# A change to a kernel

A Trainium2 kernel in raw Bass. Each change is traced through the code before it is run; then its result is given, and at the end why.

## The inputs

From the reference program:

~~~python
D_MODEL = 1024
BATCH = 1
SEQ = 512
DEPTH = 2
CHUNK = 64
EPS = 1e-6
PLE_DIM = 256
D_FF = 2816
FFN_RES = 0.5
N_EVEN = (DEPTH + 1) // 2
N_ODD = DEPTH // 2
GLA_HEADS = 4
GLA_V = D_MODEL // 2
GLA_DV = GLA_V // GLA_HEADS
GLA_QK = GLA_V // 2
GLA_DK = GLA_QK // GLA_HEADS
GLA_RANK = 16
GLA_GATE_TEMP = 16.0
LRU_WIDTH = D_MODEL // 2
LRU_BLOCKS = 8
LRU_BW = LRU_WIDTH // LRU_BLOCKS
CONV_W = 4
LRU_C = 8.0
MIX0_SPLITS = [int(c) for c in np.cumsum([GLA_QK, GLA_QK, GLA_V, GLA_V, GLA_RANK, LRU_WIDTH])]
MIX0_COLS = 2 * GLA_QK + 2 * GLA_V + GLA_RANK + 2 * LRU_WIDTH
MIX0_OUT = GLA_V + LRU_WIDTH
HG_DK = 128
HG_HEADS = D_MODEL // HG_DK
HG_DV = 128
HG_K = HG_HEADS * HG_DK
HG_V = HG_HEADS * HG_DV
MIX1_SPLITS = [HG_K, 2 * HG_K, 2 * HG_K + HG_V]
MIX1_COLS = 2 * HG_K + 2 * HG_V
MLA_HEADS = 8
QK_NOPE_DIM = 64
QK_ROPE_DIM = 32
V_HEAD_DIM = 64
Q_LORA_RANK = 256
KV_LORA_RANK = 128
QK_HEAD_DIM = QK_NOPE_DIM + QK_ROPE_DIM
D_ATTN = MLA_HEADS * V_HEAD_DIM
def setup_inputs(seed=0):
    out = dict(first_inputs(seed))
    for name, value in second_inputs(seed + 1).items():
        if name != "x":
            out[name + "_2"] = value
    return out
def setup_inputs(seed=0):
    import zlib
    import numpy as np
    out = dict(_drawn_inputs(seed))
    spreads = {}
    factors = {'ple_norm': 4.833,
     'gla_gate_bias': 3.187,
     'gla_head_norm': 2.734,
     'lru_conv_b': 2.976,
     'lru_ba': 8.0,
     'lru_bx': 8.0,
     'hgrn_lb_logits': 8.0,
     'hgrn_head_norm': 2.746,
     'norm2_w_2': 2.731,
     'b_ada_2': 3.376,
     'q_a_norm_w_2': 8.0,
     'kv_a_norm_w_2': 8.0,
     'q_nope_norm_w_2': 8.0,
     'q_pe_norm_w_2': 8.0,
     'k_nope_norm_w_2': 8.0,
     'k_pe_norm_w_2': 8.0,
     'conv_b_2': 8.0,
     'd_skip_2': 3.068,
     'ssd_norm_w_2': 4.032}
    for name, (base, spread) in spreads.items():
        noise = np.random.default_rng([zlib.crc32(name.encode()), seed]).standard_normal(out[name].shape)
        drawn = base * np.exp(spread * noise) if base else spread * noise
        out[name] = __import__('jax').numpy.asarray(drawn.astype(out[name].dtype))
    for name, factor in factors.items():
        out[name] = (out[name] * factor).astype(out[name].dtype)
    return out
~~~

## The kernel

This version passes the check below. Parts that the changes do not touch are left out, as marked.

~~~python
import numpy as np
from contextlib import ExitStack
import concourse.bass as bass
from concourse import mybir
F32 = mybir.dt.float32
F32R = mybir.dt.float32r
I32 = mybir.dt.int32
ALU = mybir.AluOpType
ACT = mybir.ActivationFunctionType
AX = mybir.AxisListType
MUL, ADD, SUB, MAX, MIN = ALU.mult, ALU.add, ALU.subtract, ALU.max, ALU.min
D, S, NF, FT, EPS = 1024, 512, 2816, 22, 1e-6
# ... lines 13 to 25 left out
        assert key in self.value, key
class Issued:
    def __init__(self, engine, inst):
        self.engine, self.inst = engine, inst
    def then_inc(self, sig, key, by=1):
        sig.count(key, by)
        self.engine.prev = (sig, key)
        if self.inst is not None:
            self.inst.then_inc(sig.sem, by)
class Engine:
    def __init__(self, e):
        self.e, self.seen, self.prev, self.side = e, {}, None, []
    def wait_ge(self, sig, key):
        if self.e is None:
            return
        v = sig.value[key]
        if self.seen.get(sig.sem.name, 0) < v:
            self.seen[sig.sem.name] = v
            self.e.wait_ge(sig.sem, v)
# ... lines 45 to 49 left out
    def dma(self, dst, src):
        return self.issue(lambda e: e.dma_start(dst, src))
# ... lines 52 to 62 left out
    def f(self, out, in_, func, **kw):
        return self.issue(lambda e: e.activation(out, in_, func, **kw))
class Vector(Engine):
# ... lines 66 to 71 left out
    def stt(self, out, a, s, b, op0, op1):
        return self.issue(lambda e: e.scalar_tensor_tensor(out=out, in0=a, scalar=s, in1=b, op0=op0, op1=op1))
    def copy(self, out, a):
        return self.issue(lambda e: e.tensor_copy(out, a))
# ... lines 76 to 88 left out
class Tensor(Engine):
    def mm(self, out, l, r, start=True, stop=True):
        return self.issue(lambda e: e.matmul(out, l, r, start=start, stop=stop, skip_group_check=True))
    def tr(self, out, in_, ident):
        return self.issue(lambda e: e.transpose(out, in_, ident))
# ... lines 94 to 104 left out
STAGES = [("ffn", 0, 0), ("mix0",), ("ffn", 0, 1), ("ple", 0), ("ffn", 1, 0), ("mix1",), ("ffn", 1, 1),
# ... lines 106 to 117 left out
def build(nc, I, out):
    with ExitStack() as ctx:
# ... lines 120 to 141 left out
        identr, _ = sb("ident", [128, 128], F32R)
        ident = identr[:, :].bitcast(F32)
# ... lines 144 to 148 left out
        R, _ = sb("R", [128, S])
# ... lines 150 to 184 left out
        vec_in, misc_in, stored = [signal(f"vec_in{i}") for i in range(3)], signal("misc_in"), signal("stored")
        used = signal("weights_used")
        formed = signal("pe_formed")
        hi_split, lo_split, ada_summed = signal("hi_split"), signal("lo_split"), signal("ada_summed")
        emptied = [Emptied(ctx.enter_context(nc.semaphore(f"emptied{i}"))) for i in range(8)]
        hi_part, squared, curved = signal("hi_part"), signal("squared"), signal("curved")
        lo_part, x_new, summed, worked = signal("lo_part"), signal("x_new"), signal("summed"), signal("worked")
# ... lines 192 to 203 left out
        def wide(key, name, W, c0, n, first=0, k0=0, kt=8):
# ... lines 205 to 335 left out
        for name, key in (("q_nope", 'q_nope_norm_w_2'), ("k_nope", 'k_nope_norm_w_2')):
            vec(name, 2, n=2, pieces=[((0, 2, 0, 64), I[key]), ((0, 2, 64, 128), I[key])])
        for name, key in (("dt_bias", 'dt_bias_2'), ("a_log", 'a_log_2'), ("d_skip", 'd_skip_2')):
            vec(name, 2, n=2, pieces=[((0, 2, 32, 40), I[key])])
        def vectors(queue, tile):
            for i, (t, dst, src) in enumerate(vec_moves):
                if t == tile:
                    last = i == 0 or all(m[0] != tile for m in vec_moves[i + 1:]) and tile != 1
                    queue.dma(dst, src).then_inc(vec_in[0 if i == 0 else 1 if tile == 0 else 2], "all" if last else ("part", i), 16)
# ... lines 345 to 356 left out
        od = out[0].rearrange("(b p) d -> p b d", p=128)
# ... lines 358 to 364 left out
            def take(self, key, hold=False, freed=None):
                while self.turn % 8 in self.held:
                    self.turn += 1
                b = self.turn % 8
                self.turn += 1
                bank_of[key] = b
                if b in self.kept:
                    self.pe.wait_ge(*self.kept[b])
                if freed is None:
                    emptied[b].expect(key)
                self.kept[b] = freed or (emptied[b], key)
                if hold:
                    self.held.add(b)
                return psum[b]
            def drop(self, key):
                self.held.discard(bank_of[key])
        def ps(key):
            return psum[bank_of.get(key, 0)]
        def left(key):
            return emptied[bank_of.get(key, 0)]
        def left_of(key):
            return (left(key), key)
        def pe_program(e):
# ... lines 388 to 390 left out
            def step(g):
                if g in ada_due:
# ... lines 393 to 396 left out
                    pe.tr(b[:, 128:256], adab[:, 128:256], ident[:, :]).then_inc(formed, ("ada", i))
# ... lines 398 to 406 left out
            def freed(s, name):
                if name[0] == "out":
                    return (x_new, (s, name[1]))
                if s[0] == "ffn2" and name[0] == "w3":
                    return (worked, (s, "gv", name[1]))
            def begin(s, names, ah, al, key, ks=range(8)):
                bs = []
                for k in ks:
                    a_h, a_l = tile(ah, k), tile(al, k)
                    for i, n in enumerate(names):
# ... lines 417 to 424 left out
                        done = pe.three(b[:, :], hi[:, k, :], lo[:, k, :], a_h, a_l, k == ks[0], k == ks[-1])
                        if k == ks[-1]:
# ... lines 427 to 443 left out
            def by_token(s, name, first, key, w=512):
                bs = [banks.take((s, name, "tok", first, t), True) for t in range(4)]
                for q in range(4):
# ... lines 447 to 449 left out
                    for t, b in enumerate(bs):
                        r = slice(128 * t, 128 * t + 128)
# ... lines 452 to 461 left out
            def means(key, src, last=None):
                b = banks.take(key)
                n = len(src) - 1
                for k in range(4):
                    for i, a in enumerate(src):
                        done = pe.mm(b[:, k:k + 1], a[:, 128 * k:128 * k + 128], last if i and last is not None else ones[:, 0:1], i == 0, i == n)
                done.then_inc(formed, key)
            def along(key, v, hold=False):
                b = banks.take(key, hold)
                for k in range(4):
                    done = pe.tr(b[:, 128 * k:128 * k + 128], v[:, k:k + 1].to_broadcast([128, 128]), ident[:, :])
                done.then_inc(formed, key)
            def token_means(s):
                if s[0] in DEFERRED:
                    b = banks.take(("tm", s))
                    pe.wait_ge(summed, (s, 7))
                    for k in range(4):
                        done = pe.tr(b[:, 128 * k:128 * k + 128], acc[:, 128 * k:128 * k + 128], ident[:, :])
# ... lines 480 to 484 left out
            def entered(s):
                bs = [banks.take((s, "T", "tok", 0, t), True) for t in range(4)]
                row = banks.take((s, "row"), True)
                for q in range(4):
# ... lines 489 to 491 left out
                    for t, b in enumerate(bs):
                        r = slice(128 * t, 128 * t + 128)
# ... lines 494 to 509 left out
            def opened(s, names):
# ... lines 511 to 516 left out
                for k in range(8):
# ... lines 518 to 530 left out
                    if k == 3:
                        b = banks.take((s, "c"))
                        pe.wait_ge(worked, (s, "shift"))
                        pe.tr(b[:, 0:128], adab[:, 0:128], ident[:, :])
                        pe.tr(b[:, 128:256], adab[:, 128:256], ident[:, :]).then_inc(formed, (s, "c"))
            def enter(s):
                if s is None or s[0] == "final":
                    return
                names = FIRST[s[0]]
                if s[0] in DEFERRED:
                    if s[0] == "ple":
                        praw = ar[:, 24:26, :].rearrange("p a n -> p (a n)").rearrange("p (b c) -> p b c", b=4)
                        pe.wait_ge(misc_in, (s, "in"))
                        for c in range(2):
                            b = banks.take((s, "pt", c), freed=(lo_part, (s, "p", c)))
                            for j in range(4):
                                done = pe.tr(b[:, 128 * j:128 * j + 128], praw[:, j, 128 * c:128 * c + 128], ident[:, :])
                            done.then_inc(formed, (s, "pt", c))
                    begin(s, names[:2], hh, hl, (s, "h"))
                    if s == STAGES[0]:
# ... lines 551 to 564 left out
                        if at == (0, 2):
                            token_means(s)
                        if at == (1, 1):
                            pe.wait_ge(pooled, ("rtok", s))
                            along(("al", s), rtok)
                else:
                    opened(s, names)
            def output():
                for t in range(8):
                    while t not in shown:
# ... lines 575 to 585 stand in the diff
                    for w in ("w1", "w3"):
                        for a in range(2):
                            product(s, (w, 2 * j + a), hh, hl, (s, "h"))
                if nxt is None:
                    chain = pe.beside(output())
                for m in range(4):
                    bs = [banks.take((s, "o", 2 * m + a), hold=True, freed=(x_new, (s, 2 * m + a))) for a in range(2)]
                    for k0, kt in ((0, 8), (8, 8), (16, 6)):
                        for a in range(2):
# ... lines 595 to 605 left out
                            if k0 == 16 and nxt is None:
                                shown.append(2 * m + a)
                enter(nxt)
                if nxt is None:
# ... lines 610 to 616 left out
            def ple(s, nxt):
# ... lines 618 to 620 left out
                def project(t):
# ... lines 622 to 624 left out
                    for k in range(2):
                        operand((s, "p"), k)
                        r = slice(128 * t, 128 * t + 128)
# ... lines 628 to 649 left out
            def mix0(s, nxt):
# ... lines 651 to 659 left out
                def decay():
# ... lines 661 to 667 left out
                    for t in range(2):
                        b = banks.take((s, "kt", t))
                        pe.wait_ge(worked, (s, "kd"))
                        for k in range(4):
                            done = pe.tr(b[:, 128 * k:128 * k + 128], A(18 + t)[:, 128 * k:128 * k + 128], ident[:, :])
# ... lines 673 to 688 left out
                def states(j):
# ... lines 690 to 692 left out
                    for i in range(2):
                        for h, b in enumerate(bs):
                            r = slice(64 * h, 64 * h + 64)
# ... lines 696 to 698 left out
                def frames(j):
# ... lines 700 to 702 left out
                    for i in range(2):
                        for d in range(4 * j, 4 * j + 4):
                            h0 = 64 * (d % 2)
                            c = 256 * (d // 2 % 2) + 128 * i
                            for q, b in enumerate(bs):
                                r = slice(64 * q, 64 * q + 64)
# ... lines 709 to 712 left out
                def turn(hd):
                    b = banks.take((s, "tt", hd))
                    pe.wait_ge(*left_of((s, "o", 1, 1)))
                    for k in range(4):
                        done = pe.tr(b[:, 128 * k:128 * k + 128], A(22 + k)[:, 128 * hd:128 * hd + 128], ident[:, :])
# ... lines 718 to 1087 left out
            def constants():
# ... lines 1089 to 1091 left out
                pe.tr(b[:, 0:128], V[:, 0, :], ident[:, :])
                pe.tr(b[:, 128:256], V[:, 1, :], ident[:, :])
                pe.tr(b[:, 256:384], V[:, 2, :], ident[:, :]).then_inc(formed, "vt12")
# ... lines 1095 to 1105 left out
            pe.wait_ge(curved, "ident")
            pe.wait_ge(pooled, "consts")
            for _ in range(4):
                pe.mm(bs[0][:, 0:128], ident[:, :], ones[:, :])
            for k in range(4):
                pe.wait_ge(x_in[k], "all")
                for t, b in enumerate(bs):
                    done = pe.tr(b[:, 128 * k:128 * k + 128], xs_in[:, k, 128 * t:128 * t + 128], ident[:, :])
# ... lines 1114 to 1118 left out
            pe.tr(b[:, 0:32], V[0:32, 0, :], ident[0:32, 0:32]).then_inc(formed, "vt0")
            b = banks.take("awake", freed=arrived(1))
            for _ in range(14):
                pe.mm(b[:, 0:128], ident[:, :], ones[:, :])
            con = constants()
            enter(STAGES[0])
            pe.beside(con)
            for i, s in enumerate(STAGES):
# ... lines 1127 to 1129 left out
        def act_program(e):
# ... lines 1131 to 1134 left out
            def step(g):
                while at[0] < len(mms) and at[0] <= g + 2:
# ... lines 1137 to 1142 left out
                    act.f(hi, src, ACT.Copy).then_inc(hi_split, i)
# ... lines 1144 to 1157 left out
            def square(s, t):
                act.wait_ge(*((x_new, (BEFORE[s], t)) if s in BEFORE else arrived(t)))
# ... lines 1160 to 1170 left out
            def norm_tile(s, t):
                name, i = {"ffn": lambda: ("ffn_norm", 16 * s[1] + 8 * s[2]), "mix0": lambda: ("mix_norm", 0),
                           "mix1": lambda: ("mix_norm", 8), "ple": lambda: ("ple_norm", 8 * s[1])}[s[0]]()
                act.wait_ge(*((x_new, (BEFORE[s], t)) if s in BEFORE else arrived(t)))
                if BEFORE.get(s, ("",))[0] == "ple":
                    act.wait_ge(used, G_of[(BEFORE[s], "gate", 7)])
                act.f(hh[:, t, :], x[:, t, :], ACT.Copy, scale=col(name, i + t)).then_inc(hi_part, (s, "h", t))
            def gained(nxt, t):
                s = normed_by(nxt)
                act.wait_ge(x_new, (BEFORE[nxt], t))
# ... lines 1181 to 1183 left out
                act.f(hh[:, t, :], x[:, t, :], ACT.Copy, scale=G[:, t:t + 1]).then_inc(hi_part, (s, "h0", t))
            def after(nxt, t):
                if nxt is None:
# ... lines 1187 to 1190 left out
                elif t < 7:
# ... lines 1192 to 1196 left out
            def squares(nxt, t):
                if nxt is None:
                    return
                square(nxt, t)
            def modulated(s, sh, t):
                bufs = [T1[0], T1[1], T3[0], T3[1]]
# ... lines 1203 to 1209 left out
                act.f(hh[:, t, :], bufs[t % 4][:, :], ACT.Identity, bias=mod[:, o + t:o + t + 1]).then_inc(hi_part, (s, "h", t))
# ... lines 1211 to 1218 left out
            def enter(s):
                if s is None or s[0] == "final":
                    return
                names = FIRST[s[0]]
                if s[0] in DEFERRED:
                    begin(s, names[:2])
                    if s == STAGES[0]:
# ... lines 1226 to 1229 left out
                    if s[0] == "ple":
# ... lines 1231 to 1234 left out
                        for c in range(4):
                            r = slice(512 * c, 512 * c + 512)
                            act.f(wh4[:, r], wraw[:, r], ACT.Copy).then_inc(hi_part, (s, "pw", c))
                        for c in range(2):
                            act.wait_ge(formed, (s, "pt", c))
                            act.f(ch[:, c, :], ps((s, "pt", c))[:, :], ACT.Copy).then_inc(hi_part, (s, "p", c))
# ... lines 1241 to 1243 left out
                    act.f(R[:, :], ps(("al", s))[:, :], ACT.Copy).then_inc(left(("al", s)), ("al", s))
# ... lines 1245 to 1248 left out
                begin(s, names)
                for t in range(8):
                    if t == 5:
                        step(G_of[(s, "w1", 1)])
                    modulated(s, 3, t)
                act.f(R[:, :], ps(("al", s))[:, :], ACT.Copy).then_inc(left(("al", s)), ("al", s))
            def output():
                bufs = [T1[0], T1[1], T3[0], T3[1], sq[0], sq[1], acc, R]
                for t in range(8):
                    while t not in shown:
# ... lines 1259 to 1265 stand in the diff
            def ffn(s, nxt):
                for j in range(11):
                    for a in range(2):
                        t = 2 * j + a
                        product(s, "w1", t)
                        if s[0] == "ffn":
                            act.wait_ge(*left_of((s, "w1", t)))
                            act.f(T1[a][:, :], T1[a][:, :], ACT.Silu).then_inc(curved, (s, "g", t))
                        elif j == 0:
                            act.wait_ge(*left_of((s, "w1", t)))
# ... lines 1276 to 1281 left out
                    for a in range(2):
# ... lines 1283 to 1285 left out
                        act.f(uh[:, t, :], T3[a][:, :], ACT.Copy).then_inc(hi_part, (s, "u", t))
                if nxt is None:
                    chain = act.beside(output())
                for m in range(4):
                    for k0 in (0, 8, 16):
                        for a in range(2):
                            step(G_of[(s, "w2", k0, 2 * m + a)])
                            act.advance()
                            if k0 == 16:
                                after(nxt, 2 * m + a)
                                if nxt is None:
                                    shown.append(2 * m + a)
                enter(nxt)
                if nxt is None:
# ... lines 1300 to 1326 left out
            def final(s, nxt):
                entered(nxt)
                act.wait_ge(formed, ("al", s))
                act.f(R[:, :], ps(("al", s))[:, :], ACT.Copy).then_inc(left(("al", s)), ("al", s))
            def part(key, src, dst):
                act.f(dst, src, ACT.Copy).then_inc(hi_part, key)
            def mix0(s, nxt):
                Gc = sm[:, 0:16].rearrange("p (j c) -> p j c", j=2)
                kdt = A(8, 2).rearrange("p a n -> p (a n)").rearrange("p (b n) -> p b n", b=4)
                bufs = [T1[0], T1[1], T3[0], T3[1]]
                for n in (("lr", 0), ("k", 0), ("k", 1)):
                    product(s, *n)
                def decay():
# ... lines 1340 to 1359 left out
                    for t in range(2):
                        act.wait_ge(formed, (s, "kt", t))
                        act.f(kdt[:, :, 128 * t:128 * t + 128], ps((s, "kt", t))[:, :].rearrange("p (b n) -> p b n", b=4),
                              ACT.Copy).then_inc(left((s, "kt", t)), (s, "kt", t))
# ... lines 1364 to 1366 left out
                def lru():
# ... lines 1368 to 1374 left out
                    def decays(t0):
# ... lines 1376 to 1380 left out
                        for t in (t0, t0 + 1):
                            act.wait_ge(curved, (s, "a", t))
                            act.f(A(30 + t), A(30 + t), ACT.Tanh, scale=clam[:, t:t + 1]).then_inc(curved, (s, "th", t))
                            act.f(bufs[t][:, :], A(ga[t]), ACT.Square).then_inc(curved, (s, "a2", t))
# ... lines 1385 to 1527 left out
            def mix2(s, nxt):
# ... lines 1529 to 1535 left out
                def convolved(t):
# ... lines 1537 to 1540 left out
                    act.f(T3[t % 2][:, :], ps((s, "xb", t))[:, :], ACT.Copy).then_inc(left((s, "xb", t)), (s, "xb", t))
                act.wait_ge(formed, (s, "row"))
                act.f(A(12)[:, 0:424], ps((s, "row"))[:, 0:424], ACT.Copy).then_inc(left((s, "row")), (s, "row"))
# ... lines 1544 to 1546 left out
                for c in (2, 0, 1):
                    act.wait_ge(formed, (s, "tt", c))
                    scale = col("q_a", 2 * l + c) if c < 2 else col("kv_a", l)
                    act.f(ch[:, c, :], ps((s, "tt", c))[:, :], ACT.Copy, scale=scale).then_inc(hi_part, (s, "a", c))
# ... lines 1551 to 1560 left out
                for k in range(4):
# ... lines 1562 to 1566 left out
                    act.f(vt[:, k, :], ps((s, "v", k))[:, :], ACT.Copy, scale=rv[:, k:k + 1]).then_inc(left((s, "v", k)), (s, "v", k))
# ... lines 1568 to 1580 left out
                def gate(t):
# ... lines 1582 to 1584 left out
                    act.f(A(24 + t), ps((s, "z", t))[:, :], ACT.Copy).then_inc(left((s, "z", t)), (s, "z", t))
                step(G_of[(s, "qu", 0)])
                for k in range(4):
# ... lines 1588 to 1591 left out
                    act.f(Qt[:, k, 0:384], ps((s, "qu", 0, k))[:, 0:384], ACT.Copy).then_inc(left((s, "qu", 0, k)), (s, "qu", 0, k))
# ... lines 1593 to 1602 left out
                act.f(T1[1][64:96, :], ps((s, "kpe"))[64:96, :], ACT.Copy).then_inc(curved, (s, "kpe"))
                act.f(A(11)[64:96, :], ps((s, "kpe"))[64:96, :], ACT.Copy).then_inc(left((s, "kpe")), (s, "kpe"))
# ... lines 1605 to 1610 left out
                def heads_turned(hd):
# ... lines 1612 to 1615 left out
                    act.f(T1[1][0:64, :], ps(key)[0:64, :], ACT.Copy, scale=kq[0:64, :]).then_inc(curved, key)
                    act.f(A(11)[0:64, :], ps(key)[64:128, :], ACT.Copy, scale=kq[64:128, :]).then_inc(left(key), key)
# ... lines 1618 to 1631 left out
                def turn(hd):
                    for k in (0, 1, 2):
# ... lines 1634 to 1637 left out
                        act.f(PT(hd, k), ps(key)[:, 0:256 if k == 2 else 512], ACT.Copy).then_inc(left(key), key)
                def values(j):
                    key = (s, "val", j)
                    act.wait_ge(formed, key)
                    act.f(Kt[:, :, 128 * j:128 * j + 128], ps(key)[:, :].rearrange(tok4, b=4), ACT.Copy).then_inc(left(key), key)
                def mixed(k):
                    if k < 3:
                        act.wait_ge(formed, (s, "qt", 7))
                        act.f(mixed_h[k].rearrange(tok4, b=4), Kt[:, :, 128 * k:128 * k + 128], ACT.Copy).then_inc(hi_part, (s, "c", k))
# ... lines 1647 to 1653 left out
                def states():
# ... lines 1655 to 1662 left out
                    def turned(t):
                        act.wait_ge(formed, (s, "xt", t))
                        act.f(Bt[t - 4], ps((s, "xt", t))[:, :], ACT.Copy).then_inc(left((s, "xt", t)), (s, "xt", t))
# ... lines 1666 to 1689 left out
                    act.f(hl[:, 6, :], A(43), ACT.Copy).then_inc(hi_part, (s, "ad"))
# ... lines 1691 to 1748 left out
            def constants():
# ... lines 1750 to 1773 left out
                act.f(turns[:, 0, :, :], angle, ACT.Sin, scale=0.5).then_inc(curved, "half")
# ... lines 1775 to 1777 left out
            act.wait_ge(pooled, "ident")
            act.f(identr[:, :], ident0, ACT.Copy).then_inc(curved, "ident")
# ... lines 1780 to 1782 left out
            act.f(above[:, :], above0, ACT.Copy).then_inc(curved, "above")
            def copied(t):
                act.wait_ge(formed, ("xin", t))
                act.f(x[:, t, :], ps(("xin", t))[:, :], ACT.Copy).then_inc(curved, ("xin", t))
            def split(g, half):
                hi, _, src, key = slices(g, half)
                act.wait_ge(*((raw_in[0], 0) if half else (first_in, "all")))
                act.f(hi, src, ACT.Copy).then_inc(hi_split, key)
# ... lines 1791 to 1816 left out
        def dve_program(e):
# ... lines 1818 to 1820 left out
            def shifted(g, some=None):
# ... lines 1822 to 1826 left out
                for t in rows:
                    k = first + t
                    shift = mod[:, 48 * s[1] + o + k:48 * s[1] + o + k + 1]
                    if k == 0:
# ... lines 1831 to 1833 left out
                        elif s[1]:
                            dve.wait_ge(formed, (("ffn2", 0), "c"))
                        dve.ts(adab[:, 0:w], src[:, t, 0:w], shift, MUL).then_inc(worked, (s, "shift", 0))
                    else:
                        dve.own()
                        dve.stt(adab[:, 0:w], src[:, t, 0:w], shift, adab[:, 0:w], MUL,
                                ADD).then_inc(worked, (s, "shift", k) if k < 7 else (s, "shift"))
            def step(g):
# ... lines 1842 to 1848 left out
                while at[0] < len(order):
# ... lines 1850 to 1857 left out
                    else:
# ... lines 1859 to 1865 left out
                        for t in range(1, 8):
                            dve.own()
                            dve.stt(adab[:, 0:256], src[:, t, :], c_act[:, t:t + 1], adab[:, 0:256], MUL,
# ... lines 1869 to 1883 left out
            def add_square(s, t):
# ... lines 1885 to 1887 left out
                if s[0] == "final":
# ... lines 1889 to 1891 left out
                    dve.stt(T1[0][:, :], sq[t % 2][:, :], f2[:, t:t + 1], T1[0][:, :], MUL, ADD).then_inc(summed, (s, "f2", t))
                dve.own()
                if t == 1:
                    e = EPS / 128 if s[0] in DEFERRED else EPS * D / 128
                    dve.stt(acc[:, :], acc[:, :], e, sq[1][:, :], ADD, ADD).then_inc(summed, (s, 1))
# ... lines 1897 to 1899 left out
            def norm_tile(s, t):
# ... lines 1901 to 1903 left out
                dve.stt(hl[:, t, :], x[:, t, :], col(name, i + t), hh[:, t, :].bitcast(F32), MUL, SUB).then_inc(lo_part, (s, "h", t))
            def gained(nxt, t):
                s = normed_by(nxt)
                dve.wait_ge(hi_part, (s, "h0", t))
                dve.stt(hl[:, t, :], x[:, t, :], G[:, t:t + 1], hh[:, t, :].bitcast(F32), MUL, SUB).then_inc(lo_part, (s, "h0", t))
            def after(nxt, t):
                if nxt is None:
# ... lines 1911 to 1916 left out
            def gains(s, name, sc):
                l = s[1]
                dve.wait_ge(worked, ("mod", 47))
                return dve.stt(G[:, :], mod[:, 48 * l + 8 * sc:48 * l + 8 * sc + 8], 1.0, cols(name, 8 * l, 8), ADD, MUL)
            def modulated(s, sh, r, key=None):
                bufs = [T1[0], T1[1], T3[0], T3[1]]
                at_sh = 48 * s[1] + 8 * sh
                def low(t):
                    dve.wait_ge(hi_part, (s, "h", t))
                    dve.stt(hl[:, t, :], bufs[t % 4][:, :], mod[:, at_sh + t:at_sh + t + 1], hh[:, t, :].bitcast(F32), ADD,
                            SUB).then_inc(lo_part, (s, "h", t))
                for t in range(8):
                    if t > 3:
                        dve.wait_ge(lo_part, (s, "h", t - 4))
                    o = dve.stt(bufs[t % 4][:, :], x[:, t, :], G[:, t:t + 1], r, MUL, MUL)
# ... lines 1932 to 1949 left out
            def token_roots(s):
# ... lines 1951 to 1953 left out
                else:
                    dve.copy(tk, ps(("tm", s))[:, 0:4]).then_inc(left(("tm", s)), ("tm", s))
            def enter(s):
                if s is None or s[0] == "final":
                    return
                names = FIRST[s[0]]
                if s[0] in DEFERRED:
                    begin(s, names[:2])
                    if s[0] == "ple":
# ... lines 1963 to 1965 left out
                        for c in range(4):
                            r = slice(512 * c, 512 * c + 512)
# ... lines 1968 to 1972 left out
                    if s == STAGES[0]:
# ... lines 1974 to 1978 left out
                    if s == STAGES[0]:
# ... lines 1980 to 1987 left out
                dve.wait_ge(formed, (s, "c"))
                dve.rsum(t8[4][:, 0:2], ps((s, "c"))[:, 0:256].rearrange("p (a n) -> p a n", a=2)).then_inc(left((s, "c")), (s, "c"))
                dve.wait_ge(formed, ("al", s))
                for t in modulated(s, 3, ps(("al", s))[:, :]):
                    pass
                step(G_of[(s, "w1", 1)])
            def output():
                bufs = [T1[0], T1[1], T3[0], T3[1], sq[0], sq[1], acc, R]
                for t in range(8):
                    while t not in shown:
# ... lines 1998 to 2006 stand in the diff
                    dve.wait_ge(squared, (s, t))
            def ffn(s, nxt):
                for j in range(11):
                    for a in range(2):
                        t = 2 * j + a
                        product(s, "w1", t)
                        if s[0] == "ffn" or j == 0:
                            dve.wait_ge(used, G_of[(s, "w1", t)])
                            dve.wait_ge(*left_of(("al", s)))
                            dve.tt(T1[a][:, :], ps((s, "w1", t))[:, :], R[:, :], MUL).then_inc(left((s, "w1", t)), (s, "w1", t))
# ... lines 2017 to 2031 left out
                if nxt is None:
                    chain = dve.beside(output())
                elif nxt[0] == "mix2":
                    gains(nxt, "norm1", 1).then_inc(worked, (nxt, "G"))
                for m in range(4):
                    for k0 in (0, 8, 16):
                        for a in range(2):
                            g = G_of[(s, "w2", k0, 2 * m + a)]
                            step(g)
                            dve.advance()
                            if m == 3 and nxt and nxt[0] == "mix2":
                                for q in {(8, 1): (0,), (16, 0): (1, 2), (16, 1): (3,)}.get((k0, a), ()):
                                    shifted(G_of[(nxt, "T", q)])
                            if k0 == 16:
                                t = 2 * m + a
# ... lines 2047 to 2053 stand in the diff
                enter(nxt)
                if nxt is None:
                    dve.finish(chain)
            def out_product(s, nxt, gate=None, rest=False):
                if nxt[0] == "ffn2":
                    gains(nxt, "norm2", 4).then_inc(worked, (nxt, "G"))
                if not rest:
                    begin(s, [("out", 0), ("out", 1)])
                for t in range(8):
                    product(s, "out", t)
# ... lines 2064 to 2066 left out
                    if gate:
                        dve.stt(x[:, t, :], b[:, :], gate(t), x[:, t, :], MUL, ADD).then_inc(x_new, (s, t))
                    else:
                        dve.tt(x[:, t, :], b[:, :], x[:, t, :], ADD).then_inc(x_new, (s, t))
# ... lines 2071 to 2074 left out
            def ple(s, nxt):
                def add(t):
# ... lines 2077 to 2081 left out
                    dve.tt(x[:, t, :], x[:, t, :], A(16 + t), ADD).then_inc(x_new, (s, t))
                if nxt[0] == "final":
# ... lines 2084 to 2087 left out
                    dve.stt(f2, cols("final_norm", 0, 8), 1.0, cols("final_norm", 0, 8), MUL, MUL).then_inc(worked, (nxt, "f2", 0))
# ... lines 2089 to 2111 left out
                if nxt[0] == "final":
                    step(G_of[(to, "T", 0)])
                    dve.wait_ge(formed, ("tm2", nxt))
                    dve.copy(r2, ps(("tm2", nxt))[:, 0:4]).then_inc(left(("tm2", nxt)), ("tm2", nxt))
# ... lines 2116 to 2122 left out
            def rescaled(t):
                s = ("final",)
                dve.wait_ge(*left_of(("al", s)))
                dve.stt(x[:, t, :], x[:, t, :], col("final_norm", t), R[:, :], MUL, MUL).then_inc(x_new, (s, t))
            def conv(key, dst, src, w, b):
                dve.own()
                dve.ts(dst, src, w(3), MUL, s2=b, op1=ADD).then_inc(worked, (*key, 0))
                for k in range(1, 4):
                    dve.own()
                    dve.stt(dst[:, k:S], src[:, 0:S - k], w(3 - k), dst[:, k:S], MUL,
# ... lines 2133 to 2136 left out
            def shares(dst, n, p=32):
                return dve.copy(dst[p:p + 32, 0:8 * n].rearrange("p (c n) -> p c n", n=n),
                                ident[p:p + 32, p:p + 8].unsqueeze(2).to_broadcast([32, 8, n]))
# ... lines 2140 to 2150 left out
            def mix0(s, nxt):
# ... lines 2152 to 2195 left out
                bufs = [T1[0], T1[1], T3[0], T3[1]]
                def lru():
                    gi, ga = [10, 11, 15, 14], [12, 13, 16, 17]
                    def inputs(t0):
# ... lines 2200 to 2203 left out
                        for t in (t0, t0 + 1):
                            dve.wait_ge(curved, (s, "a2", t))
                            dve.wait_ge(curved, (s, "th", t))
                            dve.stt(A(30 + t), bufs[t][:, :], 1.0, A(30 + t), ADD, MUL).then_inc(worked, (s, "om", t))
# ... lines 2208 to 2229 left out
                for j in range(2):
# ... lines 2231 to 2233 left out
                    dve.stt(A(20 + j), ps(k)[:, :], 0.125, R[:, :], MUL, MUL).then_inc(left(k), k)
                by_token(s, "v", 0)
                by_rows(s, "v", 0, vt)
                def states(j):
                    for c in (2 * j, 2 * j + 1):
# ... lines 2239 to 2241 left out
                        if c == 0:
                            dve.copy(sts[:, 0, :], ps(k)[:, :]).then_inc(left(k), k)
# ... lines 2244 to 2266 left out
                def turn(hd):
# ... lines 2268 to 2270 left out
                    dve.stt(A(26 + hd), ps(k)[:, :], col("gla_head_norm"), A(26 + hd), MUL, MUL).then_inc(left(k), k)
# ... lines 2272 to 2314 left out
            def mix1(s, nxt):
# ... lines 2316 to 2319 left out
                def decay(g):
# ... lines 2321 to 2325 left out
                    dve.stt(z4, z4, 0.0, w4, MIN, SUB).then_inc(worked, (s, "L", g))
# ... lines 2327 to 2348 left out
                    for t in ts:
                        dve.wait_ge(curved, (s, "dec", g))
                        dve.stt(A(24 + t), A(24 + t), onelb[:, t:t + 1], A(8 + t), MUL, MUL).then_inc(worked, (s, "kd", t))
# ... lines 2352 to 2360 left out
                for t in range(8):
# ... lines 2362 to 2367 left out
                    for i in TURNED[t]:
                        k = (s, "kt", i)
                        dve.wait_ge(formed, k)
                        dve.copy(kdt[:, :, 128 * i:128 * i + 128], ps(k)[:, :].rearrange("p (b n) -> p b n", b=4)).then_inc(left(k), k)
                stt_buf = [[A(40), A(41)], [A(42), T3[0][:, :]]]
                def states(j):
                    for c in (2 * j, 2 * j + 1):
                        new, old = stt_buf[c % 2], stt_buf[(c + 1) % 2]
                        for q in range(2):
                            k = (s, "st", c, q)
                            dve.wait_ge(formed, k)
                            if c == 0:
                                dve.copy(new[q], ps(k)[:, :]).then_inc(left(k), k)
# ... lines 2381 to 2403 left out
                def turn(*heads):
                    for hd in heads:
# ... lines 2406 to 2408 left out
                        dve.stt(A(16 + hd), ps(k)[:, :], col("hgrn_head_norm"), A(8 + hd), MUL, MUL).then_inc(left(k), k)
# ... lines 2410 to 2436 left out
            def mix2(s, nxt):
# ... lines 2438 to 2454 left out
                dve.stt(kq, col("q_nope", l), -SC, col("k_nope", l), MUL, MUL).then_inc(worked, (s, "kq"))
# ... lines 2456 to 2458 left out
                for t in range(4):
                    k = (s, "T", "tok", 0, t)
                    dve.wait_ge(used, G_of[(s, "T", 3)])
                    dve.stt(Tt[:, t, 0:424], ps(k)[:, 0:424], root[:, t:t + 1], A(12)[:, 0:424], MUL, ADD).then_inc(left(k), k)
# ... lines 2463 to 2469 left out
                for c in (2, 0, 1):
                    scale = col("q_a", 2 * l + c) if c < 2 else col("kv_a", l)
                    dve.wait_ge(hi_part, (s, "a", c))
                    dve.stt(cl[:, c, :], ps((s, "tt", c))[:, :], scale, ch[:, c, :].bitcast(F32), MUL, SUB).then_inc(lo_part, (s, "a", c))
# ... lines 2474 to 2487 left out
                for k in range(4):
                    dve.wait_ge(formed, (s, "kn", k))
                    dve.copy(Kt[:, k, :], ps((s, "kn", k))[:, :]).then_inc(left((s, "kn", k)), (s, "kn", k))
# ... lines 2491 to 2540 left out
                for k in range(4):
# ... lines 2542 to 2545 left out
                    dve.copy(Qt[:, k, 384:768], ps((s, "qu", 1, k))[:, 0:384]).then_inc(left((s, "qu", 1, k)), (s, "qu", 1, k))
# ... lines 2547 to 2557 left out
                def heads_turned(hd):
# ... lines 2559 to 2562 left out
                    dve.copy(Q[0:96, :], ps((s, "qt", hd))[0:96, :]).then_inc(left((s, "qt", hd)), (s, "qt", hd))
# ... lines 2564 to 2588 left out
                def states():
# ... lines 2590 to 2612 left out
                    def state(c):
                        k = (s, "sn", c)
                        if c == 0:
                            dve.wait_ge(formed, k)
                            dve.copy(PV[1], ps(k)[:, :]).then_inc(left(k), k)
# ... lines 2618 to 2630 left out
                    def frames(t):
# ... lines 2632 to 2634 left out
                        dve.tt(E[:, 128:S], E[:, 128:S], ps((s, "y2", t))[:, 128:S], MUL).then_inc(left((s, "y2", t)), (s, "y2", t))
                        dve.wait_ge(formed, (s, "y", t))
                        dve.stt(y, y, dskip[:, 4 * l + t:4 * l + t + 1], ps((s, "y", t))[:, :], MUL, ADD).then_inc(left((s, "y", t)), (s, "y", t))
                        dve.own()
                        dve.wait_ge(*left_of((s, "y2", t)))
                        dve.tt(y[:, 128:S], y[:, 128:S], E[:, 128:S], ADD).then_inc(worked, (s, "y0", t))
# ... lines 2641 to 2648 left out
                    dve.copy(T1[0][:, 0:64], ps((s, "dtk"))[:, 0:64]).then_inc(left((s, "dtk")), (s, "dtk"))
                    dve.wait_ge(formed, (s, "ends"))
                    dve.copy(al, ps((s, "ends"))[:, 0:32].rearrange("p (h b) -> p b h", b=4)).then_inc(left((s, "ends")), (s, "ends"))
# ... lines 2652 to 2660 left out
                    for g in range(2):
                        k = (s, "gm", g)
                        dve.wait_ge(formed, k)
                        dve.copy(Gm[g], ps(k)[:, :]).then_inc(left(k), k)
# ... lines 2665 to 2701 left out
                    dve.stt(sm[:, 4:8], sm[:, 8:12], EPS, sm[:, 12:16], ADD, ADD).then_inc(worked, (s, "v8"))
# ... lines 2703 to 2712 left out
                def between():
# ... lines 2714 to 2723 left out
                    if i == 4:
# ... lines 2725 to 2728 left out
                        dve.tt(cm[:, 0:32].rearrange("p (h b) -> p h b", b=4),
                               ad.rearrange(tok4, b=4)[:, :, 127].unsqueeze(1).to_broadcast([128, 8, 4]),
                               ident[:, 32:40].unsqueeze(2).to_broadcast([128, 8, 4]), MUL).then_inc(worked, (s, "ends"))
# ... lines 2732 to 2763 left out
            def constants():
                dve.wait_ge(formed, "vt12")
                dve.copy(VT[:, 32:384], ps("vt12")[:, 32:384]).then_inc(left("vt12"), "vt12")
# ... lines 2767 to 2769 left out
                dve.stt(t8[3][:, 0:4], cols("lru_lambda", 0, 4), 0.0, t8[2][:, 0:4], MIN, SUB).then_inc(worked, "lam3")
# ... lines 2771 to 2800 left out
                dve.copy(dskip, ps("skip")[:, 0:8]).then_inc(left("skip"), "skip")
# ... lines 2802 to 2808 left out
                dve.copy(pos, A(41)[:, 4:8].bitcast(I32)).then_inc(worked, "a0")
# ... lines 2810 to 2816 left out
                for i, cc in enumerate((c1, c2, c3)):
                    dve.own()
                    dve.stt(angle, nt, -cc, angle, MUL, ADD).then_inc(worked, ("a4", i))
# ... lines 2820 to 2825 left out
            def copied(t):
                dve.wait_ge(formed, ("xin", t))
                dve.copy(x[:, t, :], ps(("xin", t))[:, :]).then_inc(x_new, (None, t))
# ... lines 2829 to 2836 left out
            dve.copy(VT[:, 0:32], ps("vt0")[:, 0:32]).then_inc(left("vt0"), "vt0")
# ... lines 2838 to 2844 left out
            norm_tile(STAGES[0], 3)
            split(0, 1)
            split(1, 1)
            for t in range(4, 8):
                norm_tile(STAGES[0], t)
            step(0)
            for t in range(8):
                add_square(STAGES[0], t)
            con = constants()
            enter(STAGES[0])
            dve.beside(con)
            for i, s in enumerate(STAGES):
# ... lines 2857 to 2859 left out
        def pool_program(e):
            pool = Vector(e)
            n = [0]
            def then(inst, key=None):
                n[0] += 1
                inst.then_inc(pooled, ("op", n[0]) if key is None else key)
# ... lines 2866 to 2873 left out
            then(pool.select(ident0, [[-1, 128]], 0, 1, ALU.not_equal, 1.0), "ident")
# ... lines 2875 to 2883 left out
            def roots(s):
                if s is not None:
                    pool.wait_ge(*left_of(("tm", s)))
                    power(rtok, tk, 4, ("rtok", s))
            def inputs(s):
# ... lines 2889 to 2892 left out
                pool.dma(praw, I['p'][l, 0].rearrange("(b p) c -> p b c", p=128)).then_inc(misc_in, (s, "p"), 16)
                pool.dma(wraw.rearrange("p (t n) -> p t n", t=2),
# ... lines 2895 to 2902 left out
            def mix0(s, nxt):
# ... lines 2904 to 2906 left out
                for a, name in enumerate(('lru_wa', 'lru_wx')):
                    for h in range(2):
                        pool.dma(wbd[64 * h:64 * h + 64, a, :, 64 * h:64 * h + 64],
                                 I[name][0].rearrange("(t h) i j -> h i t j", h=2)[h]).then_inc(misc_in, (s, "wbd", a, h), 16)
                pool.dma(ar[0:16, 12, 0:256], I['gla_gate_up'][0]).then_inc(misc_in, (s, "in"), 16)
# ... lines 2912 to 2925 left out
            def mix2(s, nxt):
# ... lines 2927 to 2935 left out
                for i in range(2):
                    for j in range(2):
                        w = signed[:, 64 * i + 32 * j:64 * i + 32 * j + 32].unsqueeze(1).to_broadcast([128, 4, 32])
                        t4 = tables[i][j].rearrange(tok4, b=4)
                        for h in range(2):
                            c = slice(16 * h, 16 * h + 16)
# ... lines 2942 to 2975 left out
            roots(STAGES[0])
# ... lines 2977 to 2979 left out
            for w, src in rows:
                pool.dma(rowv[:, at:at + w], src.to_broadcast([128, w])).then_inc(misc_in, ("row", at), 16)
                at += w
            for b in range(4):
                pool.dma(ar[:, 41, 4 + b:5 + b].bitcast(I32),
                         I['positions_2'][0, 128 * b:128 * b + 128].rearrange("(p o) -> p o", o=1)).then_inc(misc_in, "rows" if b == 3 else ("pos", b), 16)
            pool.wait_ge(misc_in, "rows")
            for s in STAGES:
                {"ffn": ffn, "ffn2": ffn, "mix0": mix0, "mix1": mix1, "mix2": mix2, "ple": ple, "final": final}[s[0]](s, NEXT[s])
        def sp_program(e):
            sp_q = Engine(e)
            def send(n):
# ... lines 2992 to 3001 left out
                if n >= RAW:
                    sp_q.wait_ge(*tail[n - RAW])
                if n == 0:
                    (d, r), = moves
                    sp_q.dma(d[:, 0:4], r[:, 0:4]).then_inc(first_in, "all", 16)
                    moves = [(d[:, 4:8], r[:, 4:8])]
                for i, (d, r) in enumerate(moves):
                    sp_q.dma(d, r).then_inc(raw_in[n % RAW], n if i == len(moves) - 1 else (n, i), 16)
            for b in range(4):
                sp_q.dma(xs_in[:, b, :], xin[:, b, :]).then_inc(x_in[b], "all", 16)
            for n in range(len(chunks)):
# ... lines 3013 to 3020 stand in the diff
                      hi_part, squared, curved, lo_part, x_new, summed, worked, pooled]
        for program in (pe_program, act_program, dve_program, pool_program, sp_program):
            program(None)
        for sig in everything:
            sig.n = 0
        block = ctx.enter_context(nc.Block())
        block.tensor(lambda e: pe_program(e))
        block.scalar(lambda e: act_program(e))
        block.vector(lambda e: dve_program(e))
        block.gpsimd(lambda e: pool_program(e))
        block.sync(lambda e: sp_program(e))
def kernel(**inputs):
# ... lines 3033 to 3042 left out
    out = nc.dram_tensor("out_0", (1, S, D), F32, kind="ExternalOutput").ap()
# ... lines 3044 to 3046 left out
~~~

## The check

Each version is built for the chip and then run in the instruction-level simulator with its race detector on. The run must end, and the outputs must be finite and agree with the reference within bounds. A version can fail by a data race, a semaphore race, a deadlock, NaN or inf, wrong values, a read of memory that it has not written, or a refusal by the build. The simulator fills memory that was never written with NaN and refuses most reads of bytes that still belong to an earlier tile. The race detector takes semaphore waits and drains, with what follows from them, as order. Queue order serves between TensorE's matmuls and transposes, except in the row-tile case below; on another engine it does not order a compute instruction's write after an earlier compute instruction's read, whatever the distance. It also counts as data races, when nothing orders them, two engines on one PSUM bank and 32-partition quadrant, reads included; two matmuls from different row tiles of one tiling mode into one bank and quadrant; and two Pool instructions in which different Q7 cores both read or both write the same 16 partitions, the cores being counted from each operand's start partition. A wait on an engine's compute instruction covers its earlier compute instructions. Most reads of SBUF or PSUM bytes last written under another tensor's name are refused, padding included.

## Change 1, to the kernel above

~~~diff
--- before.py
+++ after.py
@@ -575,11 +575,12 @@
                         yield 1
                     if t < 6:
                         yield 1
-                    b = banks.take(("res", t))
-                    pe.wait_ge(x_new, (STAGES[-1], t))
-                    for k in range(4):
-                        done = pe.tr(b[:, 128 * k:128 * k + 128], x[:, t, 128 * k:128 * k + 128], ident[:, :])
-                    done.then_inc(formed, ("res", t))
+                    for key, ks in ((t, range(4)),) if t < 7 else (("half", (0, 1)), (t, (2, 3))):
+                        b = banks.take(("res", key))
+                        pe.wait_ge(x_new, (STAGES[-1], key))
+                        for k in ks:
+                            done = pe.tr(b[:, 128 * k:128 * k + 128], x[:, t, 128 * k:128 * k + 128], ident[:, :])
+                        done.then_inc(formed, ("res", key))
             shown = []
             def ffn(s, nxt):
                 for j in range(11):
@@ -1259,7 +1260,11 @@
                         yield 1
                     if t < 6:
                         yield 1
-                    if t % 2:
+                    if t == 7:
+                        act.wait_ge(formed, ("res", "half"))
+                        key = ("res", "half")
+                        act.f(bufs[t][:, 0:256], ps(key)[:, 0:256], ACT.Copy).then_inc(left(key), key)
+                    elif t % 2:
                         act.wait_ge(formed, ("res", t))
                         act.f(bufs[t][:, :], ps(("res", t))[:, :], ACT.Copy).then_inc(left(("res", t)), ("res", t))
             shown = []
@@ -1998,9 +2003,10 @@
                         yield 1
                     if t < 6:
                         yield 1
-                    if t % 2 == 0:
+                    if t % 2 == 0 or t == 7:
+                        c = slice(256 if t == 7 else 0, S)
                         dve.wait_ge(formed, ("res", t))
-                        dve.copy(bufs[t][:, :], ps(("res", t))[:, :]).then_inc(left(("res", t)), ("res", t))
+                        dve.copy(bufs[t][:, c], ps(("res", t))[:, c]).then_inc(left(("res", t)), ("res", t))
             shown = []
             def x_free(s, t):
                 if s != ("mix2", 0):
@@ -2047,7 +2053,9 @@
                                 dve.wait_ge(used, g)
                                 x_free(s, t)
                                 f = 0.5 if s[0] == "ffn" else mod[:, 48 * s[1] + 40 + t:48 * s[1] + 41 + t]
-                                dve.stt(x[:, t, :], ps((s, "o", t))[:, :], f, x[:, t, :], MUL, ADD).then_inc(x_new, (s, t))
+                                for c in (slice(0, 256), slice(256, S)) if nxt is None and t == 7 else (slice(0, S),):
+                                    o = dve.stt(x[:, t, c], ps((s, "o", t))[:, c], f, x[:, t, c], MUL, ADD)
+                                    o.then_inc(x_new, (s, t if c.stop == S else "half"))
                                 after(nxt, t)
                                 if nxt is None:
                                     shown.append(t)
@@ -3013,8 +3021,13 @@
                 send(n)
             bufs = [T1[0], T1[1], T3[0], T3[1], sq[0], sq[1], acc, R]
             for t in range(8):
+                o, a = od[:, :, 128 * t:128 * t + 128], bufs[t][:, :].rearrange("p (b n) -> p b n", b=4)
+                if t == 7:
+                    sp_q.wait_ge(*left_of(("res", "half")))
+                    sp_q.dma(o[:, 0:2], a[:, 0:2]).then_inc(stored, "half", 16)
+                    o, a = o[:, 2:4], a[:, 2:4]
                 sp_q.wait_ge(*left_of(("res", t)))
-                sp_q.dma(od[:, :, 128 * t:128 * t + 128], bufs[t][:, :].rearrange("p (b n) -> p b n", b=4)).then_inc(stored, t, 16)
+                sp_q.dma(o, a).then_inc(stored, t, 16)
             sp_q.wait_ge(stored, 7)
             sp_q.wait_ge(misc_in, (("ple", 1), "in"))
         everything = [*raw_in, *vec_in, *x_in, first_in, misc_in, stored, used, formed, hi_split, lo_split, ada_summed, *emptied,
~~~

### Trace

1. The diff, hunk by hunk.
 - PE `output()`: for t = 7 the single key `("res", 7)` becomes two takes, `("res", "half")` with k in (0, 1) and `("res", 7)` with k in (2, 3). Each waits on its own `x_new` key and increments `formed`.
 - ACT `output()`: t = 7 copies PSUM columns 0:256 of the "half" bank into `R[:, 0:256]`.
 - DVE `output()`: t = 7 copies PSUM columns 256:512 of the `("res", 7)` bank into `R[:, 256:512]`.
 - DVE `ffn`: the last x update for t = 7 is split into two `stt` over 0:256 and 256:512, with `x_new` keys "half" and 7.
 - SP: the store for t = 7 becomes two DMAs, token blocks 0:2 and 2:4, with `stored` keys "half" and 7.

2. PE loop. For t = 0 the iterable is `((0, range(4)),)`, giving key 0 and four transposes as before. t = 3 and t = 6 are the same. For t = 7 the trips are ("half", (0, 1)) and (7, (2, 3)). The first waits `x_new, (STAGES[-1], "half")` and reads `x[:, 7, 0:256]` into bank columns 0:256. The second waits for key 7 and reads 256:512 into the same columns of its own bank. `done` is assigned in both trips. All columns of x tile 7 are turned exactly once.

3. Are the `x_new` keys produced, in order? DVE runs `for c in (slice(0, 256), slice(256, S)) if nxt is None and t == 7`. With S = 512 the first slice has stop 256, so the key is "half"; the second has stop 512, so the key is 7. For every other t or stage the one slice is `slice(0, S)` and the key stays t. The value for "half" is one below the value for 7. Signal values are recorded by the dry run and counters reset by `sig.n = 0`, so PE sees both keys. The output transposes belong to this `nxt is None` stage, whose name must equal `STAGES[-1]`, the key already waited on for t = 0..6.

4. Does the bank of `(s, "o", 7)` become free too early? Its `freed=(x_new, (s, 2 * m + a))` with m = 3, a = 1 is key 7, the second and last reader. If a "res" take landed on that bank, PE would wait for both `stt`. DVE issues both `stt` without waiting for a "res" transpose between them, so that case is slower and not circular.

5. The two `stt` on DVE: both read bank `(s, "o", 7)` after the same `used` wait, and each reads and writes only its own half of x tile 7. The Trainium skill's DVE page warns that consecutive DVE operations do not make a read-after-write safe, but the second reads no byte written by the first. The scalar `f` is a `[128, 1]` column of `mod`, unchanged by either. PE may read x columns 0:256 while DVE writes 256:512; those bytes are disjoint.

6. PSUM collision? The Trainium skill's PSUM page counts two engines on one bank and quadrant as a collision even on different columns. ACT reads columns 0:256 of "half" while PE writes columns 256:512 of key 7, which would be fatal in one bank. Each `banks.take` does `b = self.turn % 8` then `self.turn += 1`, so key 7 gets another bank. Were holds to bring the search back to the same one, `self.pe.wait_ge(*self.kept[b])` would wait for ACT's emptying. DVE still reading the o-7 bank touches a third bank, or PE waits as in step 4.

7. `emptied` bookkeeping. PE calls `emptied[b].expect(key)` for `("res", "half")` and `("res", 7)`. ACT increments `left(("res", "half"))`, DVE increments `left(("res", 7))`, once each. ACT no longer increments key 7: its `t == 7` branch precedes `elif t % 2`. No key is emptied twice or left out. Reuse of a bank waits on the previous key, so increments on one `emptied` semaphore are serial even though ACT and DVE share it.

8. Progress of the engines. DVE handles t = 6 at the advance before the a = 1 update or later; it waits only for res 6, which needs `x_new` 6. This part is unaltered. At t = 7 DVE has already issued both `stt`, because `shown.append(t)` follows the loop. It then waits for `formed` 7, and PE's preceding "half" take can need only older emptyings or `x_new` 7. ACT reaches "half" after its copy for t = 5, whose transpose stands earlier on PE. No wait for "half" emptying stands on DVE. No cycle forms.

9. R as the shared buffer. Previously only ACT wrote it here. Which accesses precede?
 - ACT wrote R from `("al", s)` with an increment of `left(("al", s))`. DVE's j == 0 product does `dve.wait_ge(*left_of(("al", s)))`, so DVE's new write into R[:, 256:512] follows that ACT write.
 - DVE reads R in `dve.tt(T1[a][:, :], ..., R[:, :], MUL)`. Queue order would not cover DVE's own write after that read. The path is DVE read, then `x_new` 7 on DVE, then PE wait and transpose, then `dve.wait_ge(formed, ("res", 7))`. That wait orders the write.
 - ACT's write of R[:, 0:256] now depends on `x_new` "half" rather than 7. It is still later than all DVE reads of R, since the new `stt` comes after every product of the stage.
 Pool's ffn body is left out; no printed Pool line reads R.

10. ACT and DVE write R at the same time, on columns 0:256 and 256:512 of each partition. The halves are 1024 bytes each and do not overlap. Both PSUM reads are fp32 into SBUF and legal.

11. SP. `a` is R as [128, 4, 128], with block b at columns 128b. `a[:, 0:2]` is columns 0:256, written by ACT; `a[:, 2:4]` is 256:512, written by DVE. The first DMA waits `left_of(("res", "half"))`, the second `left_of(("res", 7))`. DRAM `o[:, 0:2]` and `o[:, 2:4]` are token blocks 0-1 and 2-3 at columns 896:1024. Transposed block k holds tokens 128k..128k+127, so placement matches. Partial indexing with two of three dims is also used in `d[:, 0:4]`. For t = 0..6 `o` and `a` are whole, as before.

12. `stored` count: nine DMAs of 16 give 144, and key 7 is the last counted. The DMA page warns that an intermediate value on a shared semaphore proves nothing. The only printed wait is `sp_q.wait_ge(stored, 7)`, the total, which needs every DMA's full increment. It closes.

13. Names. `c` and `o` in DVE `ffn` are plain locals, and the surrounding loops use m, k0, a and t. `key` and `c` in the generators do not replace a loop variable used afterwards. In SP, `o` and `a` are rebuilt each trip.

14. Weighing. The riskiest new access is DVE's write into R[:, 256:512], a buffer that in `output()` ACT alone filled before. The `left_of(("al", s))` wait at j == 0 and the wait on `formed, ("res", 7)` order it after ACT's write and DVE's reads. The split bank is safe through the separate `take`. The remaining risk is in omitted lines, such as Pool's use of R. The forecast is a pass.

Verdict before the run: it passes the check (chance of passing: 92 in 100).

### Result

The version passed the check.

## Why change 1 passed

A near version failed with a data race:

~~~text
PsumBankConflict: PSUM bank conflict (core 0): Activation READ(ps5) and the earlier PE WRITE(ps5) both use PSUM bank 5, partitions 0-31, and nothing orders them: the earlier instruction is PE instruction #14280 and engine Activation is only synchronized with PE instructions through #14278.
Prior Instruction I-17104 :  PE Matmult out=[dt.float32@ps5_set+384:[[512, 128], [1, 128]]] in=[dt.float32@ident_68_set:[[128, 128], [1, 128]], dt.float32@x_49_set+3968:[[4096, 128], [1, 128]]] start_tensor_calc=True stop_tensor_calc=True is_transpose=True tile_size=(128, 128) tile_position=(0, 0)  update:S[pe_formed]++1
[cut]
~~~

From that version to this one:

~~~diff
--- before.py
+++ after.py
@@ -576,11 +576,10 @@
                     if t < 6:
                         yield 1
-                    b = banks.take(("res", t))
-                    for k in range(4):
-                        pe.wait_ge(x_new, (STAGES[-1], t) if t < 7 or k > 1 else (STAGES[-1], "half"))
-                        done = pe.tr(b[:, 128 * k:128 * k + 128], x[:, t, 128 * k:128 * k + 128], ident[:, :])
-                        if t == 7 and k == 1:
-                            done.then_inc(formed, ("res", "half"))
-                    done.then_inc(formed, ("res", t))
+                    for key, ks in ((t, range(4)),) if t < 7 else (("half", (0, 1)), (t, (2, 3))):
+                        b = banks.take(("res", key))
+                        pe.wait_ge(x_new, (STAGES[-1], key))
+                        for k in ks:
+                            done = pe.tr(b[:, 128 * k:128 * k + 128], x[:, t, 128 * k:128 * k + 128], ident[:, :])
+                        done.then_inc(formed, ("res", key))
             shown = []
             def ffn(s, nxt):
@@ -1264,5 +1263,6 @@
                     if t == 7:
                         act.wait_ge(formed, ("res", "half"))
-                        act.f(bufs[t][:, 0:256], ps(("res", t))[:, 0:256], ACT.Copy).then_inc(curved, ("res", "half"))
+                        key = ("res", "half")
+                        act.f(bufs[t][:, 0:256], ps(key)[:, 0:256], ACT.Copy).then_inc(left(key), key)
                     elif t % 2:
                         act.wait_ge(formed, ("res", t))
@@ -3024,5 +3024,5 @@
                 o, a = od[:, :, 128 * t:128 * t + 128], bufs[t][:, :].rearrange("p (b n) -> p b n", b=4)
                 if t == 7:
-                    sp_q.wait_ge(curved, ("res", "half"))
+                    sp_q.wait_ge(*left_of(("res", "half")))
                     sp_q.dma(o[:, 0:2], a[:, 0:2]).then_inc(stored, "half", 16)
                     o, a = o[:, 2:4], a[:, 2:4]
~~~

The easiest place to break is PSUM. Splitting the last tile lets ACT read the first half while PE still transposes the second half. What keeps it right is `b = banks.take(("res", key))` inside the loop over ("half", (0, 1)) and (7, (2, 3)). `take` advances `self.turn`, so the two halves get different banks. If holds brought the search back to the same bank, `self.pe.wait_ge(*self.kept[b])` would wait for ACT's `left(key)` increment.

The near version took one bank for `("res", 7)` and signalled "half" after k = 1. Its message names a PE transpose to `ps5_set+384`, reading `x_49_set+3968` (7 × 512 + 384), so tile 7, k = 3, against an ACT read of ps5. ACT was synchronized only through #14278, likely the k = 1 transpose, while the write is #14280, two instructions later. Disjoint columns do not help: the check counts two engines on one bank and 32-partition quadrant, and the Trainium skill's PSUM page says the same.

That version's DVE copy of `("res", 7)` would also read ACT's bank with no printed order between them (not run as a separate fault). The separate banks remove this as well. ACT's increment moved from `curved` to `left(key)`, which pays for the new bank's emptying.

The trace in hindsight. The forecast was right, and by the real cause. Step 6 decided it: it names ACT reading columns 0:256 while PE writes 256:512, "which would be fatal in one bank", the very pair in the near version's message. The recount holds: nine stores of 16 give 144, and the halves of R are 256 × 4 = 1024 bytes. Step 9 rested on left-out lines for other uses of R, Pool's among them. Step 3 rested on the last stage's name equalling `STAGES[-1]`, and step 11 on an unprinted shape for `d`. The pass settles these for the simulator: no race on R, no missing key, no refused slice. It settles nothing about the chip.

To carry over. When a PSUM tile is signalled in halves so that another engine can start early, check that the halves lie in different banks or different 32-partition quadrants, or that every access to the shared bank and quadrant by one engine, reads included, is ordered against the other engines' accesses; disjoint columns are not enough.
